# A change to a kernel

A Trainium2 kernel in Tile for eight cores. Each change is traced through the code before it is run; then its result is given, and at the end why.

## The reference

~~~python
import jax, jax.numpy as jnp
from jax import lax
import numpy as np
D_MODEL = 2048
BATCH = 1
SEQ = 256
DEPTH = 1
HEAD_DIM = 128
N_HEADS_TOTAL = D_MODEL // HEAD_DIM
NA_HEADS = N_HEADS_TOTAL // 2
GQA_HEADS = N_HEADS_TOTAL - NA_HEADS
GQA_KV_HEADS = max(1, GQA_HEADS // 4)
NA_WIDTH = NA_HEADS * HEAD_DIM
GQA_WIDTH = GQA_HEADS * HEAD_DIM
GQA_KV_WIDTH = GQA_KV_HEADS * HEAD_DIM
MIX_WIDTH = NA_WIDTH + GQA_WIDTH
IN_PROJ_WIDTH = 3 * NA_WIDTH + GQA_WIDTH + 2 * GQA_KV_WIDTH
GRID_W = 64
NA_KH_MAX = 8
NA_KW = 16
Q_BLOCK = 128
ROPE_THETA = 10000.0
D_FF = ((8 * D_MODEL // 3) + 255) // 256 * 256
CONV_W = 3
EPS = 1e-6
kernel_name = "hybrid_natten_gqa_convffn_encoder"
def rms_norm(x, g):
    xf = x.astype(jnp.float32)
    y = xf * lax.rsqrt(jnp.mean(xf * xf, axis=-1, keepdims=True) + EPS)
    return (y * g.astype(jnp.float32)).astype(x.dtype)
def neighbourhood_attention(q, k, v, rpb):
    B, S, H, Dh = q.shape
    rows = S // GRID_W
    kh = min(NA_KH_MAX, rows)
    qg = q.reshape(B, rows, GRID_W, H, Dh)
    kg = k.reshape(B, rows, GRID_W, H, Dh)
    vg = v.reshape(B, rows, GRID_W, H, Dh)
    r = jnp.arange(rows)
    row_start = jnp.clip(r - kh // 2, 0, rows - kh)
    row_idx = row_start[:, None] + jnp.arange(kh)[None, :]
    c = jnp.arange(GRID_W)
    col_start = jnp.clip(c - NA_KW // 2, 0, GRID_W - NA_KW)
    col_in = (c[None, :] >= col_start[:, None]) & (c[None, :] < col_start[:, None] + NA_KW)
    k_rows = kg[:, row_idx]
    v_rows = vg[:, row_idx]
    scores = jnp.einsum('brqhd,brikhd->bhrqik', qg, k_rows).astype(jnp.float32) * (HEAD_DIM ** -0.5)
    dr = row_idx - r[:, None] + (NA_KH_MAX - 1)
    dc = jnp.clip(c[None, :] - c[:, None], -(NA_KW - 1), NA_KW - 1) + (NA_KW - 1)
    bias = rpb.astype(jnp.float32)[:, dr[:, None, :, None], dc[None, :, None, :]]
    bias = jnp.where(col_in[:, None, :], bias, -jnp.inf)
    scores = scores + bias[None]
    p = jax.nn.softmax(scores.reshape(B, H, rows, GRID_W, kh * GRID_W), axis=-1)
    p = p.reshape(B, H, rows, GRID_W, kh, GRID_W).astype(v.dtype)
    out = jnp.einsum('bhrqik,brikhd->brqhd', p, v_rows)
    return out.reshape(B, S, H, Dh)
def axial_rope_tables(S):
    t = jnp.arange(S)
    row = (t // GRID_W).astype(jnp.float32)
    col = (t % GRID_W).astype(jnp.float32)
    axis_dim = HEAD_DIM // 2
    inv_freq = 1.0 / (ROPE_THETA ** (jnp.arange(0, axis_dim, 2, dtype=jnp.float32) / axis_dim))
    ang = jnp.concatenate([row[:, None] * inv_freq[None, :], col[:, None] * inv_freq[None, :]], axis=-1)
    return jnp.cos(ang), jnp.sin(ang)
def apply_rope(x, cos, sin):
    xf = x.astype(jnp.float32).reshape(*x.shape[:-1], HEAD_DIM // 2, 2)
    x0, x1 = xf[..., 0], xf[..., 1]
    cb = cos[None, :, None, :]
    sb = sin[None, :, None, :]
    out = jnp.stack([x0 * cb - x1 * sb, x0 * sb + x1 * cb], axis=-1)
    return out.reshape(x.shape).astype(x.dtype)
def gqa_attention(q, k, v):
    B, S, Hq, Dh = q.shape
    Hkv = k.shape[2]
    g = Hq // Hkv
    nb = S // Q_BLOCK
    qb = q.reshape(B, nb, Q_BLOCK, Hkv, g, Dh).transpose(1, 0, 2, 3, 4, 5)
    def block(qi):
        s = jnp.einsum('bqkgd,bskd->bkgqs', qi, k).astype(jnp.float32) * (HEAD_DIM ** -0.5)
        p = jax.nn.softmax(s, axis=-1).astype(v.dtype)
        return jnp.einsum('bkgqs,bskd->bqkgd', p, v)
    o = lax.map(block, qb)
    return o.transpose(1, 0, 2, 3, 4, 5).reshape(B, S, Hq, Dh)
def depthwise_conv_centred(u, w, b):
    C = u.shape[-1]
    y = lax.conv_general_dilated(
        u, w[:, None, :].astype(u.dtype), window_strides=(1,),
        padding=[(CONV_W // 2, CONV_W // 2)],
        dimension_numbers=('NWC', 'WIO', 'NWC'), feature_group_count=C)
    return y + b.astype(u.dtype)
def hybrid_layer(x, ln1_g, w_in, na_rpb, q_norm_g, k_norm_g, na_out_g, gqa_out_g,
                 w_out, ln2_g, w_up, conv_w, conv_b, w_down, cos, sin):
    B, S, _ = x.shape
    h = rms_norm(x, ln1_g)
    proj = h @ w_in
    o1 = NA_WIDTH
    o2 = o1 + NA_WIDTH
    o3 = o2 + NA_WIDTH
    o4 = o3 + GQA_WIDTH
    o5 = o4 + GQA_KV_WIDTH
    na_q = proj[..., :o1].reshape(B, S, NA_HEADS, HEAD_DIM)
    na_k = proj[..., o1:o2].reshape(B, S, NA_HEADS, HEAD_DIM)
    na_v = proj[..., o2:o3].reshape(B, S, NA_HEADS, HEAD_DIM)
    g_q = proj[..., o3:o4].reshape(B, S, GQA_HEADS, HEAD_DIM)
    g_k = proj[..., o4:o5].reshape(B, S, GQA_KV_HEADS, HEAD_DIM)
    g_v = proj[..., o5:].reshape(B, S, GQA_KV_HEADS, HEAD_DIM)
    na_o = neighbourhood_attention(na_q, na_k, na_v, na_rpb).reshape(B, S, NA_WIDTH)
    g_q = apply_rope(rms_norm(g_q, q_norm_g), cos, sin)
    g_k = apply_rope(rms_norm(g_k, k_norm_g), cos, sin)
    gqa_o = gqa_attention(g_q, g_k, g_v).reshape(B, S, GQA_WIDTH)
    mixed = jnp.concatenate([rms_norm(na_o, na_out_g), rms_norm(gqa_o, gqa_out_g)], axis=-1)
    x = x + mixed @ w_out
    h2 = rms_norm(x, ln2_g)
    u = depthwise_conv_centred(h2 @ w_up, conv_w, conv_b)
    gate = u[..., :D_FF]
    val = u[..., D_FF:]
    x = x + (jax.nn.silu(gate) * val) @ w_down
    return x
def setup_float32(seed: int = 0) -> dict:
    key = jax.random.key(0)
    ks = jax.random.split(key, 16)
    f32 = jnp.float32
    def nrm(k, shape, scale):
        return jax.random.normal(k, shape, f32) * scale
    def gain(k, shape):
        return 1.0 + 0.02 * jax.random.normal(k, shape, f32)
    return {
        "x": jax.random.normal(ks[0], (BATCH, SEQ, D_MODEL), f32),
        "ln1_g": gain(ks[1], (DEPTH, D_MODEL)),
        "w_in": nrm(ks[2], (DEPTH, D_MODEL, IN_PROJ_WIDTH), D_MODEL ** -0.5),
        "na_rpb": nrm(ks[3], (DEPTH, NA_HEADS, 2 * NA_KH_MAX - 1, 2 * NA_KW - 1), 0.1),
        "q_norm_g": gain(ks[4], (DEPTH, HEAD_DIM)),
        "k_norm_g": gain(ks[5], (DEPTH, HEAD_DIM)),
        "na_out_g": gain(ks[6], (DEPTH, NA_WIDTH)),
        "gqa_out_g": gain(ks[7], (DEPTH, GQA_WIDTH)),
        "w_out": nrm(ks[8], (DEPTH, MIX_WIDTH, D_MODEL), MIX_WIDTH ** -0.5),
        "ln2_g": gain(ks[9], (DEPTH, D_MODEL)),
        "w_up": nrm(ks[10], (DEPTH, D_MODEL, 2 * D_FF), D_MODEL ** -0.5),
        "conv_w": nrm(ks[11], (DEPTH, CONV_W, 2 * D_FF), CONV_W ** -0.5),
        "conv_b": nrm(ks[12], (DEPTH, 2 * D_FF), 0.02),
        "w_down": nrm(ks[13], (DEPTH, D_FF, D_MODEL), D_FF ** -0.5),
        "final_g": gain(ks[14], (D_MODEL,)),
    }
def reference_float32(x, ln1_g, w_in, na_rpb, q_norm_g, k_norm_g, na_out_g, gqa_out_g,
              w_out, ln2_g, w_up, conv_w, conv_b, w_down, final_g):
    S = x.shape[1]
    cos, sin = axial_rope_tables(S)
    for l in range(DEPTH):
        x = hybrid_layer(x, ln1_g[l], w_in[l], na_rpb[l], q_norm_g[l], k_norm_g[l],
                         na_out_g[l], gqa_out_g[l], w_out[l], ln2_g[l], w_up[l],
                         conv_w[l], conv_b[l], w_down[l], cos, sin)
    return rms_norm(x, final_g)
_drawn_inputs = setup_float32
def setup_float32(seed=0):
    import zlib
    import numpy as np
    out = dict(_drawn_inputs(seed))
    spreads = {}
    factors = {'q_norm_g': 5.338,
     'k_norm_g': 4.671,
     'na_out_g': 5.085,
     'gqa_out_g': 5.213,
     'ln2_g': 4.785,
     'conv_b': 5.165,
     'final_g': 2.792}
    for name, (base, spread) in spreads.items():
        noise = np.random.default_rng([zlib.crc32(name.encode()), seed]).standard_normal(out[name].shape)
        drawn = base * np.exp(spread * noise) if base else spread * noise
        out[name] = __import__('jax').numpy.asarray(drawn.astype(out[name].dtype))
    for name, factor in factors.items():
        out[name] = (out[name] * factor).astype(out[name].dtype)
    return out
def setup_inputs():
    return {k: jnp.asarray(v).astype(jnp.bfloat16) for k, v in setup_float32(0).items()}
def reference(**inputs):
    out = reference_float32(**{k: v.astype(jnp.float32) for k, v in inputs.items()})
    return jax.tree.map(lambda v: v.astype(jnp.bfloat16), out)
~~~

## The kernel

This version passes the check below. Parts that the changes do not touch are left out, as marked.

~~~python
import numpy as np
import ml_dtypes
from concourse import bass, mybir
from concourse.libnrt import PhysicalAddress, get_dma_mask_from_physical, logical_to_physical_core_id
AF = mybir.ActivationFunctionType
ALU = mybir.AluOpType
AX = mybir.AxisListType
BF = mybir.dt.bfloat16
FH = mybir.dt.float16
F32 = mybir.dt.float32
ET = mybir.EngineType
ALL8 = ("core_a", "core_b", "hbm")
COL8 = ("hbm", "core_a", "core_b")
D = 2048
EPS = 1e-6
SC = float(128 ** -0.5)
def input_shard_spec():
    return {
        "x": (None, None, "hbm"),
        "ln1_g": (None, "hbm"),
        "w_in": (None, "hbm", None),
        "na_rpb": (None, ALL8, None, None),
# ... lines 23 to 26 left out
        "w_down": (None, None, COL8),
        "final_g": (COL8,),
    }
def _tables():
    t = np.arange(256)
    row, col = (t // 64).astype(np.float32), (t % 64).astype(np.float32)
    inv = 1.0 / (np.float32(10000.0) ** (np.arange(0, 64, 2, dtype=np.float32) / 64))
    ang = np.concatenate([row[:, None] * inv[None], col[:, None] * inv[None]], -1)
    cos, sin = np.cos(ang), np.sin(ang)
    cs = np.stack([cos, sin], 1).reshape(2, 128, 2, 64).transpose(1, 0, 2, 3).reshape(128, 256)
    c = np.arange(64)
    st = np.clip(c - 8, 0, 48)
    inside = (c[None] >= st[:, None]) & (c[None] < st[:, None] + 16)
    mask = np.where(inside, 0.0, -1e30).astype(np.float32)
    mask = np.concatenate([mask[::-1], mask[::-1]], 0)
    flip = np.kron(np.eye(2), np.eye(64)[::-1])
    tab2 = np.concatenate([mask, flip], 1)
    return np.ascontiguousarray(cs.astype(np.float16)), np.ascontiguousarray(tab2.astype(ml_dtypes.bfloat16))
def kernel(tc, ins, outs):
    nc = tc.nc
    out = outs[0]
    PE, DV, AC, GP, SP = nc.tensor, nc.vector, nc.scalar, nc.gpsimd, nc.sync
    ident_d = nc.inline_tensor(np.eye(128, dtype=ml_dtypes.bfloat16), name="ident_c")
    tab_d, tab2_d = [nc.inline_tensor(a, name=f"tab_c{i}") for i, a in enumerate(_tables())]
    scr = nc.dram_tensor("rpb_scr", [15, 128], BF)
    with (
        tc.sbuf_pool(name="sb", bufs=1) as sb,
        tc.sbuf_pool(name="wk", bufs=2) as wk,
        tc.psum_pool(name="ps", bufs=1) as ps,
    ):
        def T(shape, dt, name, tag=None):
            return sb.tile(shape, dt, name=name, tag=tag or name)
        def acc(shape, dt=F32, bufs=5):
            return ps.tile(shape, dt, name="acc", tag="acc", bufs=bufs)
        def tpt(shape, dt=BF):
            return ps.tile(shape, dt, name="tp", tag="tp", bufs=2)
        ctx = tc.manual_schedule(engines={ET.PE, ET.Activation, ET.DVE, ET.Pool})
        ctx.__enter__()
        rp = T([15, 128], BF, "rp")
# ... lines 66 to 68 left out
        wm = ps.tile([128, 256], F32, name="wm", tag="wm", bufs=1)
        def warm(n):
            for _ in range(n):
                PE.matmul(wm[:], wz[:, 0:128], wz[:], start=True, stop=True)
        warm(15)
        xf = T([128, 2, 1024], BF, "xf")
        xv = ins["x"][0].rearrange("(t p) c -> p t c", p=128)
        ident = T([128, 128], BF, "ident")
        GP.dma_start(out=ident[:], in_=ident_d[:])
        tv = T([12, 128], BF, "tv")
        GP.dma_start(out=tv[0:8, :], in_=ins["ln1_g"][0].rearrange("(k p) -> k p", p=128))
        for e, t in ((SP, 0), (AC, 1)):
            e.dma_start(out=xf[:, t], in_=xv[:, t])
        AC.dma_start(out=rp[:, 48:79], in_=ins["na_rpb"][0, 0])
        AC.preload_act_table_set("natural_log_exp_and_others")
        pid = nc.sync.partition_id()
# ... lines 85 to 93 left out
        lsc = T([128, 1], F32, "lsc")
        DV.memset(lsc[:], float(np.log(SC)))
        win = T([128, 8, 1152], BF, "win", "big")
        wi = ins["w_in"][0].rearrange("(k p) c -> p k c", p=128)
        pr = pid // 2
        kv = pid // 4
        CH = ((0, 2), (2, 3), (5, 3))
        def load_in(c, w, ks, src):
            SP.dma_start(out=win[:, ks, c:c + w], in_=wi[:, ks, bass.ds(src, w)])
        tab = T([128, 256], FH, "tab")
        tab2 = T([128, 192], BF, "tab2")
        for k0, kn in CH:
            ks = slice(k0, k0 + kn)
            load_in(896, 256, ks, pr * 256 + 3072)
            load_in(768, 128, ks, kv * 128 + pr % 2 * 256 + 4096)
            if k0 == 2:
                SP.dma_start(out=tab[:], in_=tab_d[:])
        for i in range(2):
            for k0, kn in CH:
                load_in(i * 256, 256, slice(k0, k0 + kn), pr * 256 + i * 1024)
        SP.dma_start(out=tv[8:10, :], in_=ins["ln2_g"][0].rearrange("(k p) -> k p", p=128))
        SP.dma_start(out=tv[10:11, :], in_=ins["na_out_g"][:, :])
        SP.dma_start(out=tv[11:12, :], in_=ins["gqa_out_g"][:, :])
        gq1 = T([1, 256], BF, "gq1")
        GP.dma_start(out=gq1[:, 0:128], in_=ins["q_norm_g"][0:1, :])
        GP.dma_start(out=gq1[:, 128:256], in_=ins["k_norm_g"][0:1, :])
        ones_r = T([1, 128], BF, "ones_r")
        DV.memset(ones_r[:], 1.0)
        braw = T([128, 2, 4, 64], BF, "braw")
        identh = T([128, 128], FH, "identh")
        gqf = T([128, 2, 128], BF, "gqf")
        Ct = T([128, 2, 2, 128], FH, "Ct")
        St = T([128, 2, 2, 128], FH, "St")
        def gloads():
            GP.dma_start(out=scr[:, :], in_=rp[:])
        def bloads(gate):
            DV.tensor_copy(tab2[:, 0:1], gate)
            DV.tensor_copy(braw[:, 0, :, 0], gate.broadcast_to([128, 4]))
            SP.dma_start(out=tab2[:], in_=tab2_d[:])
            brow(SP, 0)
        def brow(eng, qb):
            for r in range(2):
                src = bass.AP(tensor=scr, offset=(7 - 2 * qb - r) * 128, ap=[[1, 64], [128, 4], [1, 64]])
                eng.dma_start(out=braw[64 * r:64 * r + 64, qb], in_=src)
        cst = tab[:].rearrange("p (t a c) -> p t a c", t=2, a=2)
        gqn = T([128, 2, 128], BF, "gqn")
        gn_ = gqn[:].rearrange("p q (i two) -> p q i two", two=2)
        gv_ = gqf[:].rearrange("p q (i two) -> p q i two", two=2)
        def ctable():
            for t in range(2):
                cv = Ct[:, t].rearrange("p q (i two) -> p q i two", two=2)
                for e in range(2):
                    GP.tensor_tensor(out=cv[:, :, :, e], in0=cst[:, t, 0].unsqueeze(1).broadcast_to([128, 2, 64]), in1=gv_[:, :, :, e], op=ALU.mult)
        def stable():
            for t in range(2):
                sv = St[:, t].rearrange("p q (i two) -> p q i two", two=2)
                for e in range(2):
                    DV.tensor_tensor(out=sv[:, :, :, e], in0=cst[:, t, 1].unsqueeze(1).broadcast_to([128, 2, 64]), in1=(gn_, gv_)[e][:, :, :, 1 - e], op=ALU.mult)
        wout = T([128, 16, 256], BF, "wout")
        wo = ins["w_out"][0].rearrange("(k p) c -> p k c", p=128)
        wup = T([128, 16, 1408], BF, "wup")
        wtl = T([128, 16, 128], BF, "wtl")
        wu = ins["w_up"][0].rearrange("(k p) c -> p k c", p=128)
        cw = T([8, 704], BF, "cw")
        cwi, cbi = ins["conv_w"][0], ins["conv_b"]
        fg = T([128, 256], BF, "fg")
        small = []
        for h in range(2):
            small.append((cw[h * 4:h * 4 + 3, :], cwi[:, bass.ds(pid * 704 + h * 5632, 704)]))
            small.append((cw[h * 4 + 3:h * 4 + 4, :], cbi[0:1, bass.ds(pid * 704 + h * 5632, 704)]))
        def load_up(part, ks, n=4, hs=(0, 1)):
            c0, cn = ((0, 256), (256, 448))[part]
            for k in range(*ks, n):
                for h in hs:
                    SP.dma_start(out=wup[:, k:k + n, h * 704 + c0:h * 704 + c0 + cn], in_=wu[:, k:k + n, bass.ds(pid * 704 + h * 5632 + c0, cn)])
# ... lines 169 to 171 left out
        rx = T([128, 4, 2, 128], FH, "rx")
# ... lines 173 to 185 left out
        with tc.collective(replica_groups=G8, sems=26, shared_outs=[t[:] for t in shared]) as cc:
            sems = list(cc.sems)
            def bcast(dst, src, s, pat="R p f -> S p R f"):
                return cc.remote_dma_broadcast_einops(dst, src, remote_sem=s, repeat=pat)
            def psend(*moves):
                s = sems.pop(0)
                for arm in tc.SwitchCoreId([ET.Pool], n=128):
                    for dst, src, d in moves:
                        p = logical_to_physical_core_id(arm.logical ^ d, 0, trn_type="TRN2")
                        pa = PhysicalAddress.from_phys(p)
                        cc.remote_dma(dst, src, remote_sem=s, pid=pa.pnc, routing_id=pa.rid,
                                      dma_engine_mask=get_dma_mask_from_physical(arm.pa.phys, p))
                cc.wait_inc(s, 16 * len(moves), acquire=[m[0] for m in moves])
            def rstd(dst, mean):
                AC.activation(out=dst, in_=mean, func=AF.Ln, bias=eps[:])
                AC.activation(out=dst, in_=dst, func=AF.Exp, scale=-0.5)
# ... lines 202 to 213 left out
            def htrans(k2):
                tp = tpt([128, 2, 256])
                for kk in range(2):
                    k = 2 * k2 + kk
                    for t in range(2):
                        PE.transpose(tp[:, kk, t * 128:(t + 1) * 128], xf[:, t, k * 128:(k + 1) * 128], ident[:])
                for kk in range(2):
                    k = 2 * k2 + kk
                    if k2 % 2:
                        AC.activation(out=hT[:, k], in_=tp[:, kk], func=AF.Copy, scale=vec[:, k:k + 1])
                    else:
                        DV.tensor_scalar(out=hT[:, k], in0=tp[:, kk], scalar1=vec[:, k:k + 1], scalar2=None, op0=ALU.mult)
            gps = acc([128, 256])
            G = [acc([128, 384]) for _ in range(2)]
            Qa, Ka = [acc([128, 2, 256]) for _ in range(2)]
            def proj_g(ks, ts=(0, 1)):
                for k in ks:
                    for t in ts:
                        PE.matmul(G[t][:], hT[:, k, t * 128:(t + 1) * 128], win[:, k, 768:1152], start=k == 0, stop=False)
            def proj_v(ks):
                for k in ks:
                    for t in range(2):
                        PE.matmul(VN[:, t], hT[:, k, t * 128:(t + 1) * 128], win[:, k, 512:768], start=k == 0 and t == 0, stop=k == 7 and t == 1)
            def proj_qk(i, ks):
                A = (Qa, Ka)[i]
                for k in ks:
                    for hh in range(2):
                        c0 = i * 256 + hh * 128
                        PE.matmul(A[:, hh], win[:, k, c0:c0 + 128], hT[:, k], start=k == 0 and hh == 0, stop=k == 7 and hh == 1)
            htrans(0)
            htrans(1)
            warm(1)
            proj_g((0,))
            PE.matmul(gps[:], ones_r[:], gq1[:], start=True, stop=True)
            htrans(2)
            AC.activation(out=gqf[:].rearrange("p a c -> p (a c)"), in_=gps[:], func=AF.Copy)
            AC.activation(out=gqn[:].rearrange("p a c -> p (a c)"), in_=gps[:], func=AF.Copy, scale=-1.0)
            proj_g((1,))
            VN = acc([128, 2, 256])
            htrans(3)
            proj_g((2, 3))
            ssa = T([128, 2], F32, "ssa")
            DV.tensor_tensor(out=ssa[:], in0=rs[:], in1=ssq1[:], op=ALU.add)
            r1 = T([128, 2], F32, "r1")
            rstd(r1[:], ssa[:])
            def rowdiag(r, name):
                hi = T([128, 2], BF, name + "h")
                DV.tensor_copy(hi[:], r[:])
                hf = T([128, 2, 2], F32, name + "hf")
                DV.tensor_copy(hf[:, 0], hi[:])
                DV.tensor_tensor(out=hf[:, 1], in0=r[:], in1=hf[:, 0], op=ALU.subtract)
                dg = T([128, 2, 2, 128], BF, name + "d", "dg")
                for i in range(2):
                    for t in range(2):
                        DV.tensor_scalar(out=dg[:, i, t], in0=ident[:], scalar1=hf[:, i, t:t + 1], scalar2=None, op0=ALU.mult)
                return dg
            def rowmm(dg):
                rbp = tpt([128, 256], F32)
                for i in range(2):
                    PE.matmul(rbp[:], ones_k[:], dg[:, i].rearrange("p t f -> p (t f)"), start=i == 0, stop=i == 1)
                return rbp
            def rowcast(r, name):
                rbp = rowmm(rowdiag(r, name))
                rb = T([128, 256], F32, name)
                DV.tensor_copy(rb[:], rbp[:])
                return rb
            ctable()
            stable()
            proj_g((4,))
            r1d = rowdiag(r1, "r1b")
            for c0, cn in ((128, 256), (0, 128)):
                for t in range(2):
                    for k in range(5, 8):
                        PE.matmul(G[t][:, c0:c0 + cn], hT[:, k, t * 128:(t + 1) * 128], win[:, k, 768 + c0:768 + c0 + cn], start=False, stop=k == 7 and c0 == 0)
            r1p = rowmm(r1d)
            s_g = T([128, 2, 128], FH, "s_g")
            o_g = T([128, 2, 128], FH, "o_g")
            s_v = T([128, 2, 128], FH, "s_v")
            o_v = T([128, 2, 128], FH, "o_v")
            o_qk = T([128, 2, 256], FH, "o_qk")
            s_qk = T([128, 2, 256], FH, "s_qk")
            ha, hv = pid_a % 2, pid_v % 2
            def evac(t, o, i):
                if t == 0:
                    AC.activation(out=o, in_=i, func=AF.Copy, scale=r1[:, 0:1])
                else:
                    DV.tensor_scalar(out=o, in0=i, scalar1=r1[:, 1:2], scalar2=None, op0=ALU.mult)
            for t in range(2):
                evac(t, s_g[:, t], G[t][:, bass.ds((1 - (ha, hv)[t]) * 128 + 128, 128)])
                evac(t, rx[:, 0, t], G[t][:, 0:128])
            psend((rx[:, 1], rx[:, 0], 1), (rx[:, 2], rx[:, 0], 2), (rx[:, 3], rx[:, 0], 3), (rgq[:], s_g[:], 1))
            DV.tensor_copy(win[:, 0:8:4, 512], s_g[:, :, 0])
            for t in range(2):
                evac(t, o_g[:, t], G[t][:, bass.ds((ha, hv)[t] * 128 + 128, 128)])
            for k0 in (0, 4):
                load_in(512, 256, slice(k0, k0 + 4), pr * 256 + 2048)
            bloads(s_g[:, 1, 0:1])
            DV.tensor_copy(wout[:, 0:16:2, 0], s_g[:, 1, 0:8])
            for k0 in (8, 10, 12, 14, 0, 2, 4, 6):
                SP.dma_start(out=wout[:, k0:k0 + 2], in_=wo[:, k0:k0 + 2])
            xo = T([128, 2, 256], BF, "xo")
            DV.tensor_copy(xo[:, :, 0], s_g[:, :, 0])
            r1b = T([128, 256], F32, "r1b")
            DV.tensor_copy(r1b[:], r1p[:])
            SP.dma_start(out=xo[:], in_=xv[:, :, bass.ds(pr * 256, 256)])
            proj_qk(0, range(8))
            proj_qk(1, range(6))
            qk_flat = [A[:].rearrange("p h c -> p (h c)") for A in (Qa, Ka)]
            def part_qk(i):
                DV.scalar_tensor_tensor(out=s_qk[:, i], in0=qk_flat[i][:, bass.ds((1 - hv) * 256, 256)], scalar=SC if i == 0 else 1.0, in1=r1b[:], op0=ALU.mult, op1=ALU.mult)
            def own_qk(i):
                DV.scalar_tensor_tensor(out=o_qk[:, i], in0=qk_flat[i][:, bass.ds(hv * 256, 256)], scalar=SC if i == 0 else 1.0, in1=r1b[:], op0=ALU.mult, op1=ALU.mult)
            def send_v():
                for t in range(2):
                    AC.activation(out=s_v[:, t], in_=VN[:, t, bass.ds((1 - ha) * 128, 128)], func=AF.Copy, scale=r1[:, t:t + 1])
                psend((rvv[:], s_v[:], 1))
            def own_v():
                for t in range(2):
                    AC.activation(out=o_v[:, t], in_=VN[:, t, bass.ds(ha * 128, 128)], func=AF.Copy, scale=r1[:, t:t + 1])
            rxf = rx[:].rearrange("p d t c -> p (d t c)")
            av, ap_ = pid_v // 2 % 2, pid_p // 2 % 2
            xg = T([128, 2, 2, 128], FH, "xg")
# ... lines 336 to 347 left out
            P = [[T([128, 256], FH, f"P{g}{qb}") for qb in range(2)] for g in range(2)]
            PT = [[T([128, 256], FH, f"PT{g}{kb}") for kb in range(2)] for g in range(2)]
            S = [[None] * 2 for g in range(2)]
            O = [None] * 2
# ... lines 352 to 354 left out
            def gtrans(q):
                tp = tpt([128, 256], F32 if q else FH)
                for t in range(2):
                    if q:
                        PE.matmul(tp[:, t * 128:(t + 1) * 128], gr[:, t, 1], dgk[:, t], start=True, stop=True)
                    else:
                        PE.transpose(tp[:, t * 128:(t + 1) * 128], gr[:, t, 0], identh[:])
                return tp
            def scores(g, qbs=None):
                for qb in (range(2) if g else (qbs,)):
                    if g:
                        S[g][qb] = acc([128, 256])
                    PE.matmul(S[g][qb][:], qkT[g][:, 0, qb * 128:(qb + 1) * 128], qkT[g][:, 1], start=g == 1, stop=True)
            def sbias(qb):
                S[0][qb] = acc([128, 256])
                sv = S[0][qb][:].rearrange("p (a b) -> p a b", a=4)
                PE.matmul(S[0][qb][:], tab2[:, 64:192], braw[:, qb].rearrange("p a b -> p (a b)"), start=True, stop=False)
                PE.matmul(sv, tab2[:, 64:192], tab2[:, 0:64].unsqueeze(1).broadcast_to([128, 4, 64]), start=False, stop=False)
            def sexp(g, qb):
                AC.activation(out=P[g][qb][:], in_=S[g][qb][:], func=AF.Exp, bias=nm[g][qb][:], scale=rg[:, 0, qb:qb + 1] if g else 1.0, accum_out=sm[g][qb][:])
            def snorm(g):
                for qb in range(2):
                    DV.reciprocal(out=sm[g][qb][:], in_=sm[g][qb][:])
                    pnorm(g, qb)
            def snorm0(qb):
                DV.reciprocal(out=sm[0][qb][:], in_=sm[0][qb][:])
                pnorm(0, qb)
            def pnorm(g, qb):
                DV.tensor_scalar(out=P[g][qb][:], in0=P[g][qb][:], scalar1=sm[g][qb][:], scalar2=None, op0=ALU.mult)
            def ptrans(g):
                for kb in range(2):
                    pt = tpt([128, 256], FH)
                    for qb in range(2):
                        PE.transpose(pt[:, qb * 128:(qb + 1) * 128], P[g][qb][:, kb * 128:(kb + 1) * 128], identh[:])
                    if kb > g:
                        AC.activation(out=PT[g][kb][:], in_=pt[:], func=AF.Copy)
                    else:
                        DV.tensor_copy(PT[g][kb][:], pt[:])
            def pv(g):
                for kb in range(2):
                    PE.matmul(O[g][:], vs[:, g, kb], PT[g][kb][:], start=kb == 0, stop=kb == 1)
            def omul(g, t):
                ts = slice(t * 128, (t + 1) * 128)
                if g:
                    AC.activation(out=om[g][:, ts], in_=O[g][:, ts], func=AF.Copy, scale=vec2[:, 10 + g:11 + g])
                else:
                    DV.tensor_scalar(out=om[g][:, ts], in0=O[g][:, ts], scalar1=vec2[:, 10 + g:11 + g], scalar2=None, op0=ALU.mult)
            def osend(g, t):
                cc.wait_inc(s1[g][t], bcast(e_a[g][:, t], om[g][:, t * 128:(t + 1) * 128], s1[g][t]), acquire=[e_a[g][:, t]])
            def ossq(g):
                sq = T([128, 256], BF, f"sq{g}")
                AC.activation(out=sq[:], in_=O[g][:], func=AF.Square)
                return sq
            def ssend(g, sq):
                for t in range(2):
                    PE.matmul(ssp[:, g, t:t + 1], sq[:, t * 128:(t + 1) * 128], ones_b[:], start=True, stop=True)
                AC.activation(out=ssl[g][:], in_=ssp[:, g], func=AF.Copy)
                ss = sems.pop(0)
                cc.wait_inc(ss, bcast(e_sa[g][:], ssl[g][:], ss), acquire=[e_sa[g][:]])
            def rx2(a, h):
                return rxf[:, bass.ds(a * 512 + h * 256, 256)].rearrange("p (t c) -> p t c", t=2)
            DV.tensor_tensor(out=xg[:, :, 1], in0=rx2(av, 0), in1=rx2(av, 1), op=ALU.add)
            DV.tensor_tensor(out=xg[:, :, 0], in0=o_g[:], in1=rgq[:], op=ALU.add)
            def qksq(q):
                for t in range(2):
                    AC.activation(out=sq_j[:], in_=xg[:, t, q], func=AF.Square, scale=SC, accum_out=ssg[:, q, t:t + 1])
            def qkrstd(q):
                AC.activation(out=rg[:, q], in_=ssg[:, q], func=AF.Ln, bias=eps[:])
                if q:
                    AC.activation(out=rg[:, q], in_=rg[:, q], func=AF.Exp, scale=-0.5)
                else:
                    AC.activation(out=rg[:, q], in_=rg[:, q], func=AF.Exp, scale=-0.5, bias=lsc[:])
            qksq(1)
            qkrstd(1)
            qksq(0)
            xgp = xg[:].rearrange("p a b (i two) -> p (a b) i two", two=2)
            stp = St[:].rearrange("p a b (i two) -> p (a b) i two", two=2)
            m2p = m2[:].rearrange("p a b (i two) -> p (a b) i two", two=2)
            GP.tensor_tensor(out=m2p[:, :, :, 1], in0=xgp[:, :, :, 0], in1=stp[:, :, :, 1], op=ALU.mult)
            DV.tensor_tensor(out=m1[:], in0=xg[:], in1=Ct[:], op=ALU.mult)
            DV.tensor_tensor(out=m2p[:, :, :, 0], in0=xgp[:, :, :, 1], in1=stp[:, :, :, 0], op=ALU.mult)
            DV.tensor_tensor(out=gr[:], in0=m1[:], in1=m2[:], op=ALU.add)
            for t in range(2):
                DV.tensor_scalar(out=dgk[:, t], in0=identh[:], scalar1=rg[:, 1, t:t + 1], scalar2=None, op0=ALU.mult)
            GP.tensor_tensor(out=vs[:, 1], in0=rx2(1 - ap_, 0), in1=rx2(1 - ap_, 1), op=ALU.add)
            brow(GP, 1)
            for q in range(2):
                tq = gtrans(q)
                AC.activation(out=qkT[1][:, q], in_=tq[:], func=AF.Copy)
            qkrstd(0)
            proj_qk(1, range(6, 8))
            scores(1)
            part_qk(0)
            own_qk(0)
            def gmul(qb):
                DV.tensor_tensor(out=nm[1][qb][:], in0=nm[1][qb][:], in1=rg[:, 0, qb:qb + 1], op=ALU.mult)
            def smax(g, qb):
                DV.tensor_reduce(out=nm[g][qb][:], in_=S[g][qb][:], axis=AX.X, op=ALU.max, negate=True)
            smax(1, 0)
            part_qk(1)
            psend((rqk[:], s_qk[:], 1))
            tvp = tpt([128, 12])
            PE.transpose(tvp[:], tv[:], ident[0:12, 0:12])
            proj_v(range(8))
            gmul(0)
            sexp(1, 0)
            smax(1, 1)
            own_qk(1)
            gmul(1)
            sexp(1, 1)
            vec2 = T([128, 12], F32, "vec2")
            DV.tensor_copy(vec2[:], tvp[:])
            DV.tensor_tensor(out=qkT[0][:], in0=o_qk[:], in1=rqk[:], op=ALU.add)
            GP.tensor_copy(wup[:, 0, 0:1408:704], qkT[0][:, 0, 0:2])
            GP.tensor_copy(cw[:, 0:1], qkT[0][0:8, 0, 0:1])
            load_up(0, (0, 4))
            for o, i in small:
                SP.dma_start(out=o, in_=i)
            send_v()
            own_v()
# ... lines 475 to 506 left out
            def orstd(g):
                sst = T([128, 2], F32, f"sst{g}")
                DV.tensor_reduce(out=sst[:], in_=e_sa[g][:].rearrange("p r f -> p f r"), axis=AX.X, op=ALU.add)
                rstd(ro[g][:], sst[:])
# ... lines 511 to 513 left out
            t1 = [T([128, 256], F32, f"t1{t}") for t in range(2)]
            def outp(t, ks=range(8)):
                for k in ks:
                    PE.matmul(Pg[t][:], e_gq[:, t, k], wout[:, 8 + k], start=k == 0, stop=k == 7)
            def t1calc(t):
                DV.scalar_tensor_tensor(out=t1[t][:], in0=Pg[t][:], scalar=ro[1][:, t:t + 1], in1=xo[:, t], op0=ALU.mult, op1=ALU.add)
# ... lines 520 to 532 left out
            xT = [T([128, 2, 128], BF, f"xT{t}") for t in range(2)]
            def outg(t, ks):
                for k in ks:
                    PE.matmul(Pn[t][:], e_na[:, t, k], wout[:, k], start=k == 0, stop=k == 7)
            def send_x(t):
                for c in range(2):
                    tp = tpt([128, 128])
                    PE.transpose(tp[:], xmb[t][:, c * 128:(c + 1) * 128], ident[:])
                    if c == 0:
                        AC.activation(out=xT[t][:, 0], in_=tp[:], func=AF.Copy, scale=vec2[:, 8:9])
                    else:
                        DV.tensor_scalar(out=xT[t][:, 1], in0=tp[:], scalar1=vec2[:, 9:10], scalar2=None, op0=ALU.mult)
                    cc.wait_inc(sx[t][c], bcast(e_x[:, t, c], xT[t][:, c], sx[t][c]), acquire=[e_x[:, t, c]])
            outp(1, range(5))
            outg(0, range(8))
            DV.scalar_tensor_tensor(out=xmb[0][:], in0=Pn[0][:], scalar=ro[0][:, 0:1], in1=t1[0][:], op0=ALU.mult, op1=ALU.add)
            outp(1, range(5, 8))
            t1calc(1)
            outg(1, range(3))
            send_x(0)
            outg(1, range(3, 8))
            DV.scalar_tensor_tensor(out=xmb[1][:], in0=Pn[1][:], scalar=ro[0][:, 1:2], in1=t1[1][:], op0=ALU.mult, op1=ALU.add)
            warm(3)
            send_x(1)
            GP.tensor_copy(wup[:, 8, 704:706], xT[1][:, 0, 0:2])
            for h in range(2):
                GP.tensor_copy(wup[:, 12, h * 704:h * 704 + 2], xT[1][:, h, 0:2])
                GP.tensor_copy(wup[:, 0:16:2, h * 704 + 256], xT[1][:, h, 0:8])
            load_up(0, (8, 12), 4, (1,))
            load_up(0, (12, 16))
            load_up(1, (0, 16), 2)
            wdn = T([128, 8, 6, 256], BF, "wdn", "big")
            GP.tensor_copy(wdn[:, :, :, 0].rearrange("p r j -> p (r j)"), xT[1][:].rearrange("p c f -> p (c f)")[:, 0:48])
            wd = ins["w_down"][0].rearrange("(r c) n -> c r n", c=704)
            for j in range(5):
                for r in range(0, 8, 2):
                    SP.dma_start(out=wdn[:, r:r + 2, j, :], in_=wd[j * 128:(j + 1) * 128, r:r + 2])
            GP.tensor_copy(fg[:, 0:1], xT[1][:, 0, 0:1])
            SP.dma_start(out=fg[:], in_=ins["final_g"][:].unsqueeze(0).broadcast_to([128, 256]))
            for h in range(2):
                SP.dma_start(out=wdn[h * 64:h * 64 + 64, 0:4, 5, :], in_=wd[640:704, h::2])
            for t in range(2):
                DV.scalar_tensor_tensor(out=xm[:, t], in0=Pn[t][:], scalar=ro[0][:, t:t + 1], in1=t1[t][:], op0=ALU.mult, op1=ALU.add)
                AC.activation(out=junk[:, t, 0:256], in_=xm[:, t], func=AF.Square, scale=D ** -0.5, accum_out=s2l[:, t:t + 1])
            xlo = T([128, 256], BF, "xlo")
            ss2 = sems.pop(0)
            cc.wait_inc(ss2, bcast(e_s2[:], s2l[:], ss2), acquire=[e_s2[:]])
            DV.tensor_tensor(out=xlo[:], in0=xm[:, 1], in1=xmb[1][:], op=ALU.subtract)
            tg = [[T([128, 258], BF, f"tg{i}{h}") for h in range(2)] for i in range(2)]
            for z in tg[0] + tg[1]:
                DV.memset(z[:], 0.0)
            def up(js, ks):
                for k in ks:
                    q = k // 2
                    for j in js:
                        for h in range(2 if j < 5 else 1):
                            l = wup[:, k, h * 704 + j * 128:h * 704 + (j + 1) * 128] if j < 5 else wtl[:, k]
                            PE.matmul(U[j][:, h], l, e_x[:, :, k % 2, (q % 4) * 2 + q // 4], start=k == 0 and h == 0, stop=k == 15 and (h == 1 or j == 5))
            zy = [None] * 6
            def conv_a(j):
                nh = 2 if j < 5 else 1
                z = tg[j % 2]
                y = [wk.tile([128, 256], BF, name=f"y{h}") for h in range(nh)]
                w = [[cvw[:, j, h * 4 + q:h * 4 + q + 1] for q in range(4)] for h in range(nh)]
                for h in range(nh):
                    DV.tensor_tensor(out=z[h][:, 1:257], in0=U[j][:, h], in1=r2b[:], op=ALU.mult)
                    AC.activation(out=y[h][:], in_=z[h][:, 1:257], func=AF.Identity, scale=w[h][1], bias=w[h][3])
                zy[j] = (z, y, w)
            def conv_b(j):
                nh = 2 if j < 5 else 1
                z, y, w = zy[j]
                x0 = [wk.tile([128, 256], BF, name=f"x{h}") for h in range(nh)]
                for h in range(nh):
                    AC.activation(out=x0[h][:], in_=z[h][:, 0:256], func=AF.Copy, scale=w[h][0])
                    DV.scalar_tensor_tensor(out=y[h][:], in0=z[h][:, 2:258], scalar=w[h][2], in1=y[h][:], op0=ALU.mult, op1=ALU.add)
                zy[j] = (y, x0)
            def conv_c(j):
# ... lines 610 to 613 left out
                s = wk.tile([128, 256], BF, name="s")
# ... lines 615 to 622 left out
            def gsend(j):
                sj = sems.pop(0)
                eg = e_gv[j][0:128 if j < 5 else 64]
                cc.wait_inc(sj, bcast(eg, gv[j][:], sj), acquire=[eg])
            U = [None] * 6
# ... lines 628 to 676 left out
            Dp = [[acc([128, 256])], [acc([128, 128]) for _ in range(2)]]
            def dmm(t, l, r, start=False, stop=False):
                n = 256 // len(Dp[t])
                for i, d in enumerate(Dp[t]):
                    PE.matmul(d[:], l, r[:, i * n:(i + 1) * n], start=start, stop=stop)
            def down(t, js, stop=False):
                for j in js:
                    for r in range(8 if j < 5 else 4):
                        rr = r if j < 5 else 2 * r
                        dmm(t, e_gv[j][:, rr, t * 128:(t + 1) * 128], wdn[:, r, j], start=t + j + r == 0, stop=stop and j == js[-1] and r == (7 if j < 5 else 3))
# ... lines 687 to 700 left out
            def fsum(t):
                ss = sems.pop(0)
                cc.wait_inc(ss, bcast(e_s3[t][:], s3l[t][:], ss), acquire=[e_s3[t][:]])
            def frstd(t):
                s3 = T([128, 1], F32, f"s3{t}")
                DV.tensor_reduce(out=s3[:], in_=e_s3[t][:].rearrange("p r f -> p (r f)"), axis=AX.X, op=ALU.add)
                rstd(r3[t][:], s3[:])
            def finish(t, p0, p1):
                ps_ = slice(p0, p1)
                src = e_o[t][ps_].rearrange("p (q h) f -> p h q f", h=2)
                sc = r3[t][ps_]
                AC.activation(out=of[t][ps_, 6:8], in_=src[:, 1, 2:4], func=AF.Copy, scale=sc)
                DV.tensor_scalar(out=of[t][ps_, 0:4], in0=src[:, 0], scalar1=sc, scalar2=None, op0=ALU.mult)
                DV.tensor_scalar(out=of[t][ps_, 4:6], in0=src[:, 1, 0:2], scalar1=sc, scalar2=None, op0=ALU.mult)
                (AC if p0 else SP).dma_start(out=out[0, t * 128 + p0:t * 128 + p1, :], in_=of[t][ps_].rearrange("p q f -> p (q f)"))
# ... lines 716 to 735 left out
~~~

## The check

Each version is built for the chip and then run in the instruction-level simulator with its race detector on. The run must end, and the outputs must be finite and agree with the reference within bounds. A version can fail by a data race, a semaphore race, a deadlock, NaN or inf, wrong values, a read of memory that it has not written, or a refusal by the build. The simulator fills memory that was never written with NaN and refuses most reads of bytes that still belong to an earlier tile. Tile gives a tile its slot at its first write; tiles of one tag take their slots in the order in which the code first writes them, while other ready work may be reordered; a deadlock over slots is found when the kernel is built. The race detector takes semaphore waits and drains, with what follows from them, as order. Queue order serves between TensorE's matmuls and transposes, except in the row-tile case below; on another engine it does not order a compute instruction's write after an earlier compute instruction's read, whatever the distance. It also counts as data races, when nothing orders them, two engines on one PSUM bank and 32-partition quadrant, reads included; two matmuls from different row tiles of one tiling mode into one bank and quadrant; and two Pool instructions in which different Q7 cores both read or both write the same 16 partitions, the cores being counted from each operand's start partition. A wait on an engine's compute instruction covers its earlier compute instructions. Most reads of SBUF or PSUM bytes last written under another tensor's name are refused, padding included.

## Change 1, to the kernel above

~~~diff
--- before.py
+++ after.py
@@ -38,9 +38,8 @@
     st = np.clip(c - 8, 0, 48)
     inside = (c[None] >= st[:, None]) & (c[None] < st[:, None] + 16)
     mask = np.where(inside, 0.0, -1e30).astype(np.float32)
-    mask = np.concatenate([mask[::-1], mask[::-1]], 0)
-    flip = np.kron(np.eye(2), np.eye(64)[::-1])
-    tab2 = np.concatenate([mask, flip], 1)
+    z = np.zeros((64, 64))
+    tab2 = np.concatenate([mask[::-1], z, np.eye(64)[::-1], z], 1)
     return np.ascontiguousarray(cs.astype(np.float16)), np.ascontiguousarray(tab2.astype(ml_dtypes.bfloat16))
 def kernel(tc, ins, outs):
     nc = tc.nc
@@ -101,7 +100,7 @@
         def load_in(c, w, ks, src):
             SP.dma_start(out=win[:, ks, c:c + w], in_=wi[:, ks, bass.ds(src, w)])
         tab = T([128, 256], FH, "tab")
-        tab2 = T([128, 192], BF, "tab2")
+        tb = T([64, 11, 64], BF, "tb")
         for k0, kn in CH:
             ks = slice(k0, k0 + kn)
             load_in(896, 256, ks, pr * 256 + 3072)
@@ -111,15 +110,17 @@
         for i in range(2):
             for k0, kn in CH:
                 load_in(i * 256, 256, slice(k0, k0 + kn), pr * 256 + i * 1024)
+        load_in(512, 256, slice(0, 2), pr * 256 + 2048)
         SP.dma_start(out=tv[8:10, :], in_=ins["ln2_g"][0].rearrange("(k p) -> k p", p=128))
         SP.dma_start(out=tv[10:11, :], in_=ins["na_out_g"][:, :])
         SP.dma_start(out=tv[11:12, :], in_=ins["gqa_out_g"][:, :])
         gq1 = T([1, 256], BF, "gq1")
         GP.dma_start(out=gq1[:, 0:128], in_=ins["q_norm_g"][0:1, :])
         GP.dma_start(out=gq1[:, 128:256], in_=ins["k_norm_g"][0:1, :])
+        fgr = T([1, 256], BF, "fgr")
+        SP.dma_start(out=fgr[:], in_=ins["final_g"][:].unsqueeze(0))
         ones_r = T([1, 128], BF, "ones_r")
         DV.memset(ones_r[:], 1.0)
-        braw = T([128, 2, 4, 64], BF, "braw")
         identh = T([128, 128], FH, "identh")
         gqf = T([128, 2, 128], BF, "gqf")
         Ct = T([128, 2, 2, 128], FH, "Ct")
@@ -127,14 +128,9 @@
         def gloads():
             GP.dma_start(out=scr[:, :], in_=rp[:])
         def bloads(gate):
-            DV.tensor_copy(tab2[:, 0:1], gate)
-            DV.tensor_copy(braw[:, 0, :, 0], gate.broadcast_to([128, 4]))
-            SP.dma_start(out=tab2[:], in_=tab2_d[:])
-            brow(SP, 0)
-        def brow(eng, qb):
-            for r in range(2):
-                src = bass.AP(tensor=scr, offset=(7 - 2 * qb - r) * 128, ap=[[1, 64], [128, 4], [1, 64]])
-                eng.dma_start(out=braw[64 * r:64 * r + 64, qb], in_=src)
+            DV.tensor_copy(tb[:, 0:8:7, 0], gate)
+            SP.dma_start(out=tb[:, 7:11].rearrange("p a b -> p (a b)"), in_=tab2_d[:])
+            SP.dma_start(out=tb[:, 0:7], in_=bass.AP(tensor=scr, offset=4 * 128, ap=[[1, 64], [128, 7], [1, 64]]))
         cst = tab[:].rearrange("p (t a c) -> p t a c", t=2, a=2)
         gqn = T([128, 2, 128], BF, "gqn")
         gn_ = gqn[:].rearrange("p q (i two) -> p q i two", two=2)
@@ -256,12 +252,14 @@
             DV.tensor_tensor(out=ssa[:], in0=rs[:], in1=ssq1[:], op=ALU.add)
             r1 = T([128, 2], F32, "r1")
             rstd(r1[:], ssa[:])
-            def rowdiag(r, name):
+            def rowsplit(r, name):
                 hi = T([128, 2], BF, name + "h")
                 DV.tensor_copy(hi[:], r[:])
                 hf = T([128, 2, 2], F32, name + "hf")
                 DV.tensor_copy(hf[:, 0], hi[:])
                 DV.tensor_tensor(out=hf[:, 1], in0=r[:], in1=hf[:, 0], op=ALU.subtract)
+                return hf
+            def rowdiag(hf, name):
                 dg = T([128, 2, 2, 128], BF, name + "d", "dg")
                 for i in range(2):
                     for t in range(2):
@@ -273,19 +271,18 @@
                     PE.matmul(rbp[:], ones_k[:], dg[:, i].rearrange("p t f -> p (t f)"), start=i == 0, stop=i == 1)
                 return rbp
             def rowcast(r, name):
-                rbp = rowmm(rowdiag(r, name))
+                rbp = rowmm(rowdiag(rowsplit(r, name), name))
                 rb = T([128, 256], F32, name)
                 DV.tensor_copy(rb[:], rbp[:])
                 return rb
             ctable()
             stable()
             proj_g((4,))
-            r1d = rowdiag(r1, "r1b")
+            r1s = rowsplit(r1, "r1b")
             for c0, cn in ((128, 256), (0, 128)):
                 for t in range(2):
                     for k in range(5, 8):
                         PE.matmul(G[t][:, c0:c0 + cn], hT[:, k, t * 128:(t + 1) * 128], win[:, k, 768 + c0:768 + c0 + cn], start=False, stop=k == 7 and c0 == 0)
-            r1p = rowmm(r1d)
             s_g = T([128, 2, 128], FH, "s_g")
             o_g = T([128, 2, 128], FH, "o_g")
             s_v = T([128, 2, 128], FH, "s_v")
@@ -299,24 +296,28 @@
                 else:
                     DV.tensor_scalar(out=o, in0=i, scalar1=r1[:, 1:2], scalar2=None, op0=ALU.mult)
             for t in range(2):
+                evac(t, rx[:, 0, t], G[t][:, 0:128])
                 evac(t, s_g[:, t], G[t][:, bass.ds((1 - (ha, hv)[t]) * 128 + 128, 128)])
-                evac(t, rx[:, 0, t], G[t][:, 0:128])
             psend((rx[:, 1], rx[:, 0], 1), (rx[:, 2], rx[:, 0], 2), (rx[:, 3], rx[:, 0], 3), (rgq[:], s_g[:], 1))
-            DV.tensor_copy(win[:, 0:8:4, 512], s_g[:, :, 0])
-            for t in range(2):
-                evac(t, o_g[:, t], G[t][:, bass.ds((ha, hv)[t] * 128 + 128, 128)])
-            for k0 in (0, 4):
-                load_in(512, 256, slice(k0, k0 + 4), pr * 256 + 2048)
-            bloads(s_g[:, 1, 0:1])
-            DV.tensor_copy(wout[:, 0:16:2, 0], s_g[:, 1, 0:8])
-            for k0 in (8, 10, 12, 14, 0, 2, 4, 6):
-                SP.dma_start(out=wout[:, k0:k0 + 2], in_=wo[:, k0:k0 + 2])
+            DV.tensor_copy(win[:, 2:8:3, 512], s_g[:, :, 0])
+            evac(0, o_g[:, 0], G[0][:, bass.ds(ha * 128 + 128, 128)])
+            for k0 in (2, 5):
+                load_in(512, 256, slice(k0, k0 + 3), pr * 256 + 2048)
+            bloads(s_g[0:64, 1, 0:2])
+            DV.tensor_copy(wout[:, 8:16:2, 0], s_g[:, 1, 0:4])
+            DV.tensor_copy(wout[:, 0, 0:1], s_g[:, 1, 0:1])
+            def load_out(ks):
+                for k0 in ks:
+                    SP.dma_start(out=wout[:, k0:k0 + 2], in_=wo[:, k0:k0 + 2])
+            load_out((8, 10, 12, 14, 0))
             xo = T([128, 2, 256], BF, "xo")
-            DV.tensor_copy(xo[:, :, 0], s_g[:, :, 0])
+            r1d = rowdiag(r1s, "r1b")
+            evac(1, o_g[:, 1], G[1][:, bass.ds(hv * 128 + 128, 128)])
             r1b = T([128, 256], F32, "r1b")
-            DV.tensor_copy(r1b[:], r1p[:])
-            SP.dma_start(out=xo[:], in_=xv[:, :, bass.ds(pr * 256, 256)])
-            proj_qk(0, range(8))
+            proj_qk(0, range(6))
+            r1p = rowmm(r1d)
+            AC.activation(out=r1b[:], in_=r1p[:], func=AF.Copy)
+            proj_qk(0, range(6, 8))
             proj_qk(1, range(6))
             qk_flat = [A[:].rearrange("p h c -> p (h c)") for A in (Qa, Ka)]
             def part_qk(i):
@@ -367,9 +368,9 @@
                     PE.matmul(S[g][qb][:], qkT[g][:, 0, qb * 128:(qb + 1) * 128], qkT[g][:, 1], start=g == 1, stop=True)
             def sbias(qb):
                 S[0][qb] = acc([128, 256])
-                sv = S[0][qb][:].rearrange("p (a b) -> p a b", a=4)
-                PE.matmul(S[0][qb][:], tab2[:, 64:192], braw[:, qb].rearrange("p a b -> p (a b)"), start=True, stop=False)
-                PE.matmul(sv, tab2[:, 64:192], tab2[:, 0:64].unsqueeze(1).broadcast_to([128, 4, 64]), start=False, stop=False)
+                for r in range(2):
+                    m = 3 - 2 * qb - r
+                    PE.matmul(S[0][qb][:], tbf[:, 576 - 64 * r:704 - 64 * r], tbf[:, m * 64:m * 64 + 256], start=r == 0, stop=False)
             def sexp(g, qb):
                 AC.activation(out=P[g][qb][:], in_=S[g][qb][:], func=AF.Exp, bias=nm[g][qb][:], scale=rg[:, 0, qb:qb + 1] if g else 1.0, accum_out=sm[g][qb][:])
             def snorm(g):
@@ -437,7 +438,8 @@
             for t in range(2):
                 DV.tensor_scalar(out=dgk[:, t], in0=identh[:], scalar1=rg[:, 1, t:t + 1], scalar2=None, op0=ALU.mult)
             GP.tensor_tensor(out=vs[:, 1], in0=rx2(1 - ap_, 0), in1=rx2(1 - ap_, 1), op=ALU.add)
-            brow(GP, 1)
+            tbf = tb[:].rearrange("p a b -> p (a b)")
+            GP.tensor_tensor(out=tb[:, 0:7], in0=tb[:, 0:7], in1=tb[:, 7:8].broadcast_to([64, 7, 64]), op=ALU.add)
             for q in range(2):
                 tq = gtrans(q)
                 AC.activation(out=qkT[1][:, q], in_=tq[:], func=AF.Copy)
@@ -453,6 +455,10 @@
             smax(1, 0)
             part_qk(1)
             psend((rqk[:], s_qk[:], 1))
+            DV.tensor_copy(wout[:, 2:8:2, 0], s_qk[:, 1, 0:3])
+            DV.tensor_copy(xo[:, :, 0], s_qk[:, 1, 0:2])
+            load_out((2, 4, 6))
+            SP.dma_start(out=xo[:], in_=xv[:, :, bass.ds(pr * 256, 256)])
             tvp = tpt([128, 12])
             PE.transpose(tvp[:], tv[:], ident[0:12, 0:12])
             proj_v(range(8))
@@ -567,13 +573,14 @@
             for j in range(5):
                 for r in range(0, 8, 2):
                     SP.dma_start(out=wdn[:, r:r + 2, j, :], in_=wd[j * 128:(j + 1) * 128, r:r + 2])
-            GP.tensor_copy(fg[:, 0:1], xT[1][:, 0, 0:1])
-            SP.dma_start(out=fg[:], in_=ins["final_g"][:].unsqueeze(0).broadcast_to([128, 256]))
+            fgp = ps.tile([128, 256], F32, name="fgp", tag="wm", bufs=1)
+            PE.matmul(fgp[:], ones_r[:], fgr[:], start=True, stop=True)
             for h in range(2):
                 SP.dma_start(out=wdn[h * 64:h * 64 + 64, 0:4, 5, :], in_=wd[640:704, h::2])
             for t in range(2):
                 DV.scalar_tensor_tensor(out=xm[:, t], in0=Pn[t][:], scalar=ro[0][:, t:t + 1], in1=t1[t][:], op0=ALU.mult, op1=ALU.add)
                 AC.activation(out=junk[:, t, 0:256], in_=xm[:, t], func=AF.Square, scale=D ** -0.5, accum_out=s2l[:, t:t + 1])
+            AC.activation(out=fg[:], in_=fgp[:], func=AF.Copy)
             xlo = T([128, 256], BF, "xlo")
             ss2 = sems.pop(0)
             cc.wait_inc(ss2, bcast(e_s2[:], s2l[:], ss2), acquire=[e_s2[:]])
~~~

### Trace

1. Hunks in order.
 - `_tables`: `tab2` becomes [64, 256] = reversed mask, zeros, flip, zeros.
 - `tab2` and `braw` tiles are replaced by `tb` [64, 11, 64] BF.
 - Early `load_in(512, 256, slice(0, 2), ...)`; new `fgr` [1, 256] loaded on SP.
 - `bloads`: one gate copy and two SP loads; `brow` is gone.
 - `rowdiag` is split into `rowsplit` and `rowdiag(hf, name)`; `rowcast` follows.
 - `rx` is evacuated before `s_g`; the gates of `win` and `wout` change; `load_out` takes five pairs; `rowdiag` and `o_g[:, 1]` come later; `rowmm` goes inside `proj_qk(0)`; `r1b` moves to AC.
 - `sbias`: two matmuls with K=64 from `tbf`.
 - `brow(GP, 1)` becomes an in-place Pool add on `tb`.
 - `wout` pairs 2, 4, 6 and `xo` load after `part_qk(1)`.
 - `fg` is built by a matmul into `fgp`, tag "wm", then an AC copy.

2. Bias layout. Flat `tb` columns: blocks 0..6 are 0..447, mask 448..511, zeros 512..575, flip 576..639, zeros 640..703. The table's 256 columns fill `tb[:, 7:11]` exactly. For r=0 the stationary slice is 576:704 = [flip, 0]; for r=1 it is 512:640 = [0, flip]. So r=0 feeds output partitions 0..63 and adds zero to 64..127, and r=1 does the reverse. Both slices are 128 wide and inside 704.

3. Are the moving blocks the right table rows? The load starts at `offset=4 * 128`, so block b holds table row 4+b. With `m = 3 - 2 * qb - r`: qb=0 gives m=3 and 2 (rows 7..10 and 6..9); qb=1 gives m=1 and 0 (rows 5..8 and 4..7). The removed `brow` began at row 7-2qb-r: 7, 6, 5, 4. They match. The largest slice end is 3*64+256=448, exclusive, so the raw mask block is never read as bias. The largest DRAM index is 512+63+768+63=1406 of 1920, the same extent that the old loads touched (row 10, column 126), so no newly unwritten byte of `scr` is read.

4. Is the mask still applied? It was a separate matmul with the mask broadcast over four blocks; now `GP.tensor_tensor(out=tb[:, 0:7], in0=tb[:, 0:7], in1=tb[:, 7:8].broadcast_to([64, 7, 64]), op=ALU.add)` adds it. Both the mask and the raw rows use reversed query order, and flip reverses both together. Adding 0 is exact in bf16; adding -1e30 yields about -1e30, finite. Zero weights times -1e30 give zero, not NaN, so the other half is unharmed. The values agree.

5. PSUM accumulation in `sbias`. r=0 has `start=True` over 128 output partitions and 256 columns; r=1 and `scores(0, qb)` have start=False and add. The Trainium skill's PSUM page states that the starting matmul clears the bits and later ones accumulate; all quadrants are written by r=0. Could row tiles race? Both K=64 operands start at partition 0, hence the same row tile; the following K=128 matmul is another mode covering those rows. No two different row tiles of one mode meet in this bank.

6. The Pool add. Operands are in SBUF, BF, all starting at partition 0, so each Q7 core reads and writes its own partitions. Input and output coincide element for element. Writers before it: the gate copy, then the two SP DMAs covering blocks 0..6 and 7..11; Tile orders the add after both. The gate `tb[:, 0:8:7, 0]` selects blocks 0 and 7, shape [64, 2], against `s_g[0:64, 1, 0:2]`, [64, 2]. Each DMA overlaps one gated element. Could Pool wait for ever? The tb loads need `s_g`, and `scr` filled by `gloads`, a Pool DMA; the call to `gloads` is in unseen lines but had to precede the old SP read of `scr` too. `tbf` is assigned before any printed call of `sbias`; the printed stretch from its definition contains none earlier.

7. Coverage of `win` columns 512:768. Early: k 0..1; gated: `for k0 in (2, 5)` slices 2..4 and 5..7. All eight are loaded. The gate `win[:, 2:8:3, 512]` picks k=2, 5, one in each later DMA; the source `s_g[:, :, 0]` is [128, 2]. `proj_v(range(8))` reads after all of them.

8. Coverage of `wout`: 8, 10, 12, 14, 0, then 2, 4, 6: sixteen rows. Gate shapes: `8:16:2` is 4 against `s_g[:, 1, 0:4]`; `wout[:, 0, 0:1]` is [128, 1]; `2:8:2` is 3 against `s_qk[:, 1, 0:3]`. `s_qk[:, 1]` is written by `part_qk(1)` just before. `xo[:, :, 0]` is [128, 2] against `s_qk[:, 1, 0:2]`. Can SP stall something that `s_qk` itself needs? It needs Qa, Ka and `r1b`, whose `win` loads are issued earlier; what follows on SP is needed only later. `xo` is first read in `t1calc` among the printed lines.

9. Order of `r1b`. PE: `proj_qk(0, range(6))`, then `rowmm(r1d)`, then k 6..7. `rowmm` writes a "tp" bank, Qa is an "acc" bank, so the open Qa group is undisturbed. DV writes `r1d` after the gates and before `evac(1, o_g...)`; it reads `hf` and `ident`, both written. AC copies PSUM F32 to SBUF F32 before `part_qk` reads it. AC waits only on PE work whose loads are not gated by AC's later work. No circle.

10. Slots. "acc" first writes are G0, G1, gps, Qa, Ka, S10, S11, VN: does the late G1 evacuation block one? `evac(1, o_g[:, 1], ...)` precedes every `part_qk` on DV and needs only G1 and `r1`, so G1 frees before VN requires it. The "tp" order still has the `rowmm` tile before the `gtrans` tiles. "dg" has one more distance between split and diag but the same users in order.

11. The split of `rowdiag`: `hf[:, i, t:t + 1]` indexes the returned [128, 2, 2] tile. `rowcast` passes `rowsplit(r, name)`. A direct call with the old argument in unseen lines cannot be judged; none is printed.

12. `fgp`. `ps.tile(..., tag="wm", bufs=1)` takes the bank of `wm`. PSUM stays 5+2+1=8 banks. The slot comes free after the last access of `wm`; the last printed is `warm(3)`, before `send_x(1)`, thus earlier on PE. Would a later `warm` deadlock? Yes: `wm` could then be released only behind `fgp` on the same in-order queue. No such call is printed after this point; lines 628 to 676 are left out and not guessed at.

13. `fgp` values: `ones_r` [1, 128] by `fgr` [1, 256], K=1, as in the `gps` matmul; 1.0 times bf16 is exact in F32 and returns exactly to BF. `fgr` is filled by SP from `final_g`, whose local length was already 256 in the removed load. `fg` is fully written by AC before any printed or later reader. The dropped gate on `fg` carried no data.

14. Space: `tb` takes 1408 bytes against 384+1024 removed; `fgr` adds 512. Growth is small. No semaphore is popped anew, and the order of `psend` calls is unchanged.

15. Weighing. No printed fault was found. The riskiest access is `tb` modified in place by Pool and read by PE through shifted windows; the row arithmetic `m = 3 - 2 * qb - r` against `offset=4 * 128` closes it. The remaining doubt is a later use of `wm` in unseen lines. The version is expected to pass.

Verdict before the run: it passes the check (chance of passing: 79 in 100).

### Result

The version passed the check.

## Why change 1 passed

A near version produced NaN or inf:

~~~text
concourse.bass_interp.WorkerFailure: Worker process crashed during simulation: 3 (exit code 1), 4 (exit code 1)
Worker 3 raised bass_rust.NonfiniteError: unnamed has 16384 nonfinite elements, 50%
(The other workers' errors are in this exception's `raised`, and on stderr.)
~~~

From that version to this one:

~~~diff
--- before.py
+++ after.py
@@ -371,5 +371,5 @@
                 for r in range(2):
                     m = 3 - 2 * qb - r
-                    PE.matmul(S[0][qb][:], tbf[:, 512 - 64 * r:640 - 64 * r], tbf[:, m * 64:m * 64 + 256], start=r == 0, stop=False)
+                    PE.matmul(S[0][qb][:], tbf[:, 576 - 64 * r:704 - 64 * r], tbf[:, m * 64:m * 64 + 256], start=r == 0, stop=False)
             def sexp(g, qb):
                 AC.activation(out=P[g][qb][:], in_=S[g][qb][:], func=AF.Exp, bias=nm[g][qb][:], scale=rg[:, 0, qb:qb + 1] if g else 1.0, accum_out=sm[g][qb][:])
~~~

The riskiest place is the pair of stationary windows in `sbias`. In `tb`, columns 0..447 hold bias rows with the mask already added, 448..511 the mask, 512..575 zeros, 576..639 the flip and 640..703 zeros. The line `tbf[:, 576 - 64 * r:704 - 64 * r]` takes 576..703, flip then zeros, for r=0, and 512..639, zeros then flip, for r=1. Each matmul therefore fills 64 output partitions and adds exact zero to the other 64, since 0 times -1e30 is 0. The moving rows `m = 3 - 2 * qb - r` start at table rows 7, 6, 5 and 4, as `brow` did.

The near version's windows were 64 columns lower: 512..639 for r=0, and 448..575, mask then zeros, for r=1. The mask became a multiplier of rows that hold -1e30 themselves. Each mask column has at least 40 of its 64 entries at -1e30 (a row has 48), so any two columns share at least 16 such partitions. Every sum on output partitions 0..63 then contains 1e60, beyond fp32. That is 64 × 256 = 16384 elements, half of 128 × 256, as the message counts. It calls the tensor `unnamed`; the likely one is `S[0][qb]`. The deciding rule, where the windows fall in `tb`, comes from the code.

On a chip. No chip run of this version is shown, and a pass in the simulator leaves that open.

The trace in hindsight. The forecast was right. Step 2 decided it by placing both windows, and steps 3 and 4 completed it: the rows match and zero weights meet finite -1e30. The one slip is in step 6, which writes blocks 7..11 where `tb[:, 7:11]` covers 7..10; nothing rests on it. The pass settles, for the simulator, the doubts left on unseen lines: in step 6 that `gloads` runs early enough and `tbf` is set before `sbias` is called, in step 11 that no other caller passes `rowdiag` its old argument, and in step 12 that no later use of `wm` blocks `fgp`. Step 4 showed why zero weights are safe but did not ask what the mask block itself would do as a weight, which is what the near version shows.

To carry over. When shifted windows of one packed tile serve as matmul weights, work out the columns of every window against the block layout: a window that reaches a -1e30 mask block, multiplied by rows masked with -1e30, overflows fp32.
